# A change to a kernel

A Trainium2 kernel in raw Bass. Each change is traced through the code before it is run; then its result is given, and at the end why.

## The inputs

From the reference program:

~~~python
D_MODEL = 1024
BATCH = 1
SEQ = 512
DEPTH = 1
MIX_WIDTH = D_MODEL
MOBA_WIDTH = MIX_WIDTH // 2
MOBA_HEAD_DIM = 64
MOBA_HEADS = MOBA_WIDTH // MOBA_HEAD_DIM
MOBA_BLOCK = 256
MOBA_TOPK = 3
QUERY_CHUNK = 128
GDN_WIDTH = MIX_WIDTH - MOBA_WIDTH
GDN_HEAD_DIM = 128
GDN_HEADS = GDN_WIDTH // GDN_HEAD_DIM
GDN_CONV = 4
GDN_CHUNK = 64
IN_SPLITS = (MOBA_WIDTH,) * 4 + (GDN_WIDTH,) * 4 + (GDN_HEADS, GDN_HEADS)
IN_WIDTH = sum(IN_SPLITS)
RMS_EPS = 1e-6
NEG_INF = -1e30
A_HEADS = 4
A_DK = 128
A_DV = 128
A_CHUNK = 64
A_QK_W = A_HEADS * A_DK
A_V_W = A_HEADS * A_DV
B_HEADS = 8
B_KV_GROUPS = 2
B_HPG = B_HEADS // B_KV_GROUPS
B_HEAD_DIM = 64
B_Q_W = B_HEADS * B_HEAD_DIM
B_KV_W = B_KV_GROUPS * B_HEAD_DIM
CMP_LEN = 32
CMP_STRIDE = 16
CMP_HIDDEN = 256
SEL_LEN = 64
SEL_TOPK = 16
WINDOW = 512
Q_BLOCK = 128
FORCE_SCORE = 1e4
NEG = -1e30
ROPE_THETA = 500000.0
ROT_DIM = B_HEAD_DIM // 4
D_FF = 4 * D_MODEL
EPS = 1e-6
N_IN = int(sum(IN_SIZES))
def setup_inputs(seed=0):
    out = dict(first_inputs(seed))
    for name, value in second_inputs(seed + 1).items():
        if name != "x":
            out[name + "_2"] = value
    return out
def setup_inputs(seed=0):
    import zlib
    import numpy as np
    out = dict(_drawn_inputs(seed))
    spreads = {}
    factors = {'norm1_g_2': 5.4,
     'lb_param_2': 2.814,
     'hgrn_norm_g_2': 8.0,
     'cmp_pe_k_2': 8.0,
     'cmp_pe_v_2': 38.128,
     'cmp_w1_k_2': 2.87,
     'cmp_w2_k_2': 2.875,
     'norm2_g_2': 14.184,
     'final_g_2': 7.791}
    for name, (base, spread) in spreads.items():
        noise = np.random.default_rng([zlib.crc32(name.encode()), seed]).standard_normal(out[name].shape)
        drawn = base * np.exp(spread * noise) if base else spread * noise
        out[name] = __import__('jax').numpy.asarray(drawn.astype(out[name].dtype))
    for name, factor in factors.items():
        out[name] = (out[name] * factor).astype(out[name].dtype)
    return out
~~~

## The kernel

This version passes the check below. Parts that the changes do not touch are left out, as marked.

~~~python
from contextlib import ExitStack
import numpy as np
import concourse.bass as bass
from concourse import mybir
F32 = mybir.dt.float32
F32R = mybir.dt.float32r
I32 = mybir.dt.int32
ALU = mybir.AluOpType
ACT = mybir.ActivationFunctionType
AX = mybir.AxisListType.X
P = 128
T = 512
NT = T // P
D = 1024
KD = D // P
# ... lines 16 to 18 left out
H1, DH = 8, 64
HG, DG = 4, 128
N_CMP, CMP_C = 31, 32
# ... lines 22 to 116 left out
def two_blocks(nc, units, consts, params, x, w_ba, norm_post, final_g, positions, pe_kv, w1_kv, w2_kv, out):
# ... lines 118 to 120 left out
    def sb(name, shape, dtype, at):
        return nc.alloc_sbuf_tensor_at(name, shape, dtype, offset=base + int(at * KB))
    with ctx:
# ... lines 124 to 128 left out
        SMALL = sb("small", [P, 384], F32, 14.5)
# ... lines 130 to 141 left out
        ident = const("ident")
# ... lines 143 to 175 left out
        aux = [nc.alloc_psum_tensor(f"aux{b}", [P, NC], F32) for b in range(4)]
# ... lines 177 to 190 left out
        flip_lo = sem("flip_lo")
# ... lines 192 to 210 left out
        def split_product(pe, bank, first_operand, second_operand, start, stop):
            (ah, al), (bh, bl) = first_operand, second_operand
            nc.tensor.matmul(bank, ah, bh, start=start, stop=False)
            nc.tensor.matmul(bank, ah, bl, start=False, stop=False)
            return nc.tensor.matmul(bank, al, bh, start=False, stop=stop)
        def weight_piece(pe, unit, j, b, k0, hi, lo, slab, first, last, tokens_out, halves=(0, 1)):
# ... lines 217 to 221 left out
            for kk in halves:
                k = k0 + kk
                cols = slice(b * P, (b + 1) * P)
# ... lines 225 to 246 left out
            def fill(n):
                end = min(at[0] + int(2 * n), 8 * units)
                while at[0] < end:
                    p, half = divmod(at[0], 2)
                    j, b = divmod(p, 4)
                    halves = (0, 1) if half == 0 and at[0] + 2 <= end else (half,)
                    weight_piece(pe, unit + j, j, b, 2 * j, hi, lo, slab, j == 0, j == units - 1, tokens_out, halves)
                    at[0] += len(halves)
# ... lines 255 to 260 left out
        def flip_chunk(pe, source, k, n):
            if n >= 4:
                pe.wait_ge(flip_lo, n - 3)
                pe.wait_ge(flip_hi, n - 3)
            for t in range(NT):
                done = nc.tensor.transpose(aux[k % 4][:, t * P:(t + 1) * P], source(t, k), ident)
            done.then_inc(flipped, 1)
        def flip_on_tensor(pe, source, chunks, count):
            for k in range(chunks):
                flip_chunk(pe, source, k, count + k)
        def residual_chunk(t, k):
            return X[:, t, k * P:(k + 1) * P]
        def weight_unit(pe, unit, j, hi, lo, slab, tokens_out, count):
            pe.wait_ge(flip_lo, count + 2 * j + 2)
            for b in range(4):
                weight_piece(pe, unit + j, j, b, 2 * j, hi, lo, slab, j == 0, j == UPS - 1, tokens_out)
        def opening_slab(pe, unit, slab, tokens_out, count, chunk_ready, rows):
# ... lines 278 to 280 left out
            pe.wait_ge(flip_lo, count + 2)
# ... lines 282 to 288 left out
            pe.wait_ge(flip_lo, count + KD)
            pe.wait_ge(consts_in, 16)
            pe.wait_ge(diag_ready, rows + 1)
            nc.tensor.matmul(aux[0][:], const("ones"), diag[:], start=True, stop=True).then_inc(row_summed, 1)
            weight_unit(pe, unit, 3, ht_hi, ht_lo, slab, tokens_out, count)
        def flip_hi_part(act, hi, chunks, count, weight, first=0):
            for k in range(first, chunks):
                act.wait_ge(flipped, count + k + 1)
                nc.scalar.activation(hi[:, k], aux[k % 4][:], ACT.Copy, scale=weight(k)).then_inc(flip_hi, 1)
        def flip_lo_chunk(eng, hi, lo, k, count, weight):
            eng.wait_ge(flip_hi, count + k + 1)
            nc.vector.scalar_tensor_tensor(out=lo[:, k], in0=aux[k % 4][:], scalar=weight(k),
                                           in1=hi[:, k].bitcast(F32), op0=ALU.mult,
                                           op1=ALU.subtract).then_inc(flip_lo, 1)
# ... lines 303 to 307 left out
        FLIP_A, FLIP_B = FLIP2 + KD, FLIP2 + KD + 4
# ... lines 309 to 318 left out
        def rstd_diagonal(step):
            for t in range(NT):
                done = nc.vector.tensor_scalar(diag[:, t * P:(t + 1) * P], ident, rstd[:, t:t + 1], None, ALU.mult)
# ... lines 322 to 324 left out
        def rstd_row(eng, rows):
            eng.wait_ge(row_summed, rows + 1)
            nc.vector.tensor_copy(R[:], aux[0][:]).then_inc(row_ready, 1)
            eng.wait_ge(row_ready, rows + 1)
        def small(a, n):
            return SMALL[:, a:a + n]
        ff_scale = small(348, 4)
        ss, rstd, tmp4 = small(0, 4), small(4, 4), small(8, 4)
        beta, gcol, ba, rkq, ssq = small(16, 16), small(32, 16), small(48, 32), small(80, 32), small(112, 32)
        eg, egl, dl, c_bk = small(144, 16), small(160, 16), small(176, 16), small(192, 16)
        c_kbg, c_kdec, c_rq = small(208, 16), small(224, 16), small(240, 16)
        half_ss, eps_col, deviation = small(340, 8), small(365, 1), small(366, 4)
        go_ss, go_rs, t32, nega = small(272, 16), small(288, 16), small(304, 32), small(336, 4)
        nmin, psum_, rs8 = small(0, 16), small(48, 16), small(80, 16)
# ... lines 339 to 353 left out
        def attention_on_tensor(pe, first, steps, B, score, values, fill):
            def scores(n):
# ... lines 356 to 363 left out
                score(n, B.scores[n % B.ring][:, :w], slice(t * P, (t + 1) * P), w).then_inc(scored, 1)
            def flip(n):
# ... lines 366 to 368 left out
                for j in range(n % NT + 1):
                    done = nc.tensor.transpose(B.flips[n % len(B.flips)][:, j * P:(j + 1) * P],
                                               B.pr[:, n % B.ring, j * P:(j + 1) * P], ident)
                done.then_inc(probs_flipped, 1)
            def weigh(n):
# ... lines 374 to 377 left out
                for j in range(t + 1):
                    done = nc.tensor.matmul(B.values[n % len(B.values)][:, :DH],
# ... lines 380 to 391 left out
        def attention_on_scalar(act, first, steps, B, beside):
            def move(n):
                w = (n % NT + 1) * P
                act.wait_ge(probs_flipped, first + n + 1)
                nc.scalar.activation(B.pt[:, n % 2, :w], B.flips[n % len(B.flips)][:, :w],
                                     ACT.Copy).then_inc(probs_out, 1)
            for n in range(steps + B.lag):
                if n < steps:
# ... lines 400 to 403 left out
                    nc.scalar.activation(B.pr[:, n % B.ring, :w], B.pr[:, n % B.ring, :w], ACT.Exp,
                                         scale=-1.0, bias=nmin[:, m:m + 1],
# ... lines 406 to 409 left out
        def attention_on_vector(eng, first, steps, B, step, stage, parts, opened, bias, gate, result, beside):
# ... lines 411 to 416 left out
            def negate(n):
# ... lines 418 to 422 left out
                nc.vector.tensor_tensor_reduce(
                    out=B.pr[:, n % B.ring, :w], in0=B.scores[n % B.ring][:, :w], in1=bias(n)[:, T - w:],
                    scale=1.0, scalar=3.0e38, op0=ALU.add, op1=ALU.min,
                    accum_out=nmin[:, m:m + 1]).then_inc(biased, 1)
            def finish(n):
# ... lines 428 to 435 left out
                nc.vector.scalar_tensor_tensor(out=result(n), in0=B.values[n % len(B.values)][:, :DH],
# ... lines 437 to 456 left out
        on = {n: sem(n) for n in names}
        def as_heads(bank):
            return bank[:].rearrange("p (h t) -> p h t", h=HG)
        def as_blocks(bank, rows=slice(0, P)):
            return bank[rows, 0:HG * DH].rearrange("p (h t) -> p h t", h=HG)
# ... lines 462 to 470 left out
        PB2 = sb("feature_major_2", [P, 16, T], F32, 96)
        PA2 = sb("token_major_2", [P, 3, NT, NC], F32, 128)
        VH, AG, VSW = PA2[:, 0], PA2[:, 1], PA2[:, 2]
# ... lines 474 to 480 left out
        rope_t = sb("rope_temp", [P, 2, T], F32, 194)
        pos = sb("positions_sb", [P, T], I32, 202)
        ks2 = sb("k_split_2", [P, 2, 2, T], F32R, 160)
        kt2 = sb("k_turned_2", [P, 2, 2, T], F32R, 136)
        kc2 = sb("cmp_tokens", [P, 2, 2, T], F32, 198)
        xc = sb("cmp_blocks", [P, 2, 2, 8, 2, CMP_C], F32, 176)
        w1 = sb("cmp_w1", [P, 2, 8, 256], F32, 96)
# ... lines 488 to 493 stand in the diff
        vcz = sb("cmp_values", [P, 2, 4, DH], F32, 134)
        lc = sb("cmp_logits", [P, NT, 8, CMP_C], F32, 184)
        pc = sb("cmp_probs", [P, NT, 8, CMP_C], F32, 188)
        pct = sb("cmp_probs_t", [P, NT, 2, P], F32, 192)
        q_st2 = [sb("q_split_even", [P, 2, T], F32R, 168), sb("q_split_odd", [P, 2, T], F32R, 128)]
        pr2 = sb("probs_2", [P, 2, T], F32, 172)
        pt2 = sb("probs_t_2", [P, 2, T], F32, 176)
        branch_banks = Banks([aux[0], aux[1]], [aux[2]], [aux[3]], pr2, pt2)
        gate_a = sb("gate_tanh_a", [P, 8, T], F32, 96)
# ... lines 503 to 511 left out
        last_y = [small(352 + t, 1) for t in range(NT)]
        c1, c2, h_ss, h_rs = small(16, 4), small(20, 4), small(32, 16), small(48, 16)
        neg_c1, decs = small(28, 4), (small(24, 4), small(12, 4))
        mn16, sm16 = small(64, 16), small(80, 16)
        names2 = ("x2_squares lb_in lb_tanh lb_done h_am gate_th h_th h_lf h_b h_exps h_tail h_et "
                 "h_kl h_ktflip h_ktm h_attn h_kv h_states h_o h_oa h_summed rot_ready rot_used roped "
                 "cmp_moved cmp_blocks hid_out hid4_ready cmp_kv cmp_z c_scores c_shift c_exp c_probs "
                 "c_flip k_split_2 c_flip_out c_values c_out sine m_merged mt_hi_s mt_lo_s x3_squares "
                 "square_s ffhi_s fflo_s x4_squares final_s final_n last_scale trig_in gate_tanh v_scaled g_silu ya_ready hid_zero ").split()
        for n in names2:
            on[n] = sem(n)
        pos_in, fin_in, pe_in, w2_in = sem("pos_in"), sem("fin_in"), sem("pe_in"), sem("w2_in")
        keys_turned = sem("keys_turned")
        w1_in = [sem(f"w1_in{j}") for j in range(2)]
        w1_used = sem("w1_used")
        CHUNKS = HG_CHUNK
        def chunked(buf):
# ... lines 529 to 535 stand in the diff
            nc.tensor.matmul(bank[:], const("rope_swap"), PB2[:, ch], start=True, stop=True)\
                .then_inc(on["rot_ready"], 1)
        def hgrn_head_on_tensor(pe, h, fill):
            KD, KT, QL, KL = (HB[f"{n}{h % 2}"] for n in ("KD", "KT", "QL", "KL"))
            fill(4)
            if h == 3:
                pe.wait_ge(on["rot_used"], 4)
# ... lines 543 to 545 left out
            for t in range(NT):
                done = nc.tensor.transpose(aux[0][:, t * P:(t + 1) * P], KL[:, t * P:(t + 1) * P], ident)
# ... lines 548 to 550 left out
            for t in range(NT):
                a, m, z = t * P, t * P + CHUNKS, (t + 1) * P
                qd = PB2[:, h]
# ... lines 554 to 581 left out
        def pe_second(pe):
            pe.wait_ge(flip_hi, FLIP2 - 2)
            pe.wait_ge(flip_lo, FLIP2 - 2)
            for t in range(NT):
                pe.wait_ge(on["post_done"], t + 1)
                for k in range(2):
                    done = nc.tensor.transpose(aux[k][:, t * P:(t + 1) * P], residual_chunk(t, k), ident)
# ... lines 589 to 591 left out
            pe.wait_ge(flip_lo, FLIP2 + 2)
# ... lines 593 to 600 left out
            pe.wait_ge(flip_lo, FLIP2 + 4)
# ... lines 602 to 605 left out
            pe.wait_ge(flip_lo, FLIP2 + 6)
            fill(4)
            pe.wait_ge(flip_lo, FLIP2 + 8)
# ... lines 609 to 612 left out
            weight_slab(pe, U_B2 + UPS, ht_hi, ht_lo, SLAB_B2 + 1, False)
            weight_slab(pe, U_AI, ht_hi, ht_lo, SLAB_AI, True)
            for b in range(4):
                pe.wait_ge(acc_out[b], SLAB_Q2)
            for h in range(HG):
                hgrn_head_on_tensor(pe, h, slab_in_pieces(pe, h * UPS + U_Q2, ht_hi, ht_lo, h + SLAB_Q2, h >= 2))
            fill = slab_in_pieces(pe, U_GATE, ht_hi, ht_lo, SLAB_GATE, False)
# ... lines 620 to 671 stand in the diff
                                                   pc[:, 2 * a + t, 4 * g:4 * g + 4], ident)
                done.then_inc(on["c_flip"], 1)
            for t in range(NT):
                pe.wait_ge(on["c_flip_out"], t // 2 + 1)
                if t >= 2:
                    pe.wait_ge(on["c_out"], t - 1)
                for g in range(2):
                    done = nc.tensor.matmul(aux[t % 2][:, g * 256:(g + 1) * 256], pct[:, t, g], vcz[:, g],
# ... lines 680 to 683 left out
            def branch_fill(n):
                for p in range(pieces_by(n - 1), pieces_by(n)):
                    if p < 48:
                        gates[p // 16](1)
                    else:
                        halves[(p - 48) // 8](1)
            def branch_values(n, j):
                a = n // STEPS * P + n // NT % 2 * DH
                return VSW[:, j, a:a + DH]
            def branch_score(n, bank, tokens, w):
                branch, group = n // STEPS, n // NT % 2
                q = q_st2[n // 8 % 2][:, group, tokens]
                nc.tensor.matmul(bank, q, ks2[:, branch, group, :w], start=True, stop=False)
                return nc.tensor.matmul(bank, q, kt2[:, branch, group, :w], start=False, stop=True)
# ... lines 698 to 700 left out
            flip_on_tensor(pe, lambda t, k: YB[:, t, k * P:(k + 1) * P], 4, FLIP_B)
            with pe.Fori(0, 2) as s:
                weight_slab(pe, s * 2 + (U_BR + 4), yb_hi, yb_lo, s + (SLAB_BR + 2), False, units=2,
                            operand=(flip_lo, FLIP_B))
# ... lines 705 to 738 left out
        def hgrn_exps_on_scalar(act, h):
# ... lines 740 to 745 left out
            nc.scalar.activation(HB[f"KD{h % 2}"][:], HB["B"][:], ACT.Exp, scale=-1.0).then_inc(on["h_exps"], 1)
# ... lines 747 to 749 left out
        def hgrn_head_on_scalar(act, h):
            act.wait_ge(on["h_ktflip"], h + 1)
            nc.scalar.activation(HB["KTM"][:], aux[0][:], ACT.Copy).then_inc(on["h_ktm"], 1)
            act.wait_ge(on["h_o"], h + 1)
            nc.scalar.activation(OA[:, :, h], aux[3][:].rearrange("p (t d) -> p t d", t=NT),
                                 ACT.Copy).then_inc(on["h_oa"], 1)
# ... lines 756 to 758 left out
        def act_second(act):
# ... lines 760 to 771 left out
            nc.scalar.activation(deviation, ss, ACT.Sqrt, scale=1.0 / D,
                                 bias=eps_col).then_inc(on["x2_squares"], 1)
            act.wait_ge(on["lb_in"], 1)
            nc.scalar.activation(c1, c1, ACT.Tanh, scale=0.5).then_inc(on["lb_tanh"], 1)
            for b in range(4):
                act.wait_ge(acc_out[b], SLAB_AI)
            nc.scalar.activation(PB2[:, 4:8], PB2[:, 4:8], ACT.Tanh, scale=0.5).then_inc(on["h_th"], 1)
            act.wait_ge(on["h_th"], 1)
            act.wait_ge(on["lb_done"], 1)
            for h in range(HG):
                nc.scalar.activation(LF[:, h], PB2[:, 4 + h], ACT.Ln, scale=c1[:, h:h + 1],
# ... lines 783 to 785 left out
            for b in range(4):
                wait_bank(act, b, SLAB_AI, U_AI + UPS - 1)
                nc.scalar.activation(VH[:, b], acc[b][:], ACT.Copy, scale=rstd[:, b:b + 1]).then_inc(acc_out[b], 1)
            act.wait_ge(on["trig_in"], 1)
            nc.scalar.activation(rope[:], rope[:], ACT.Sin).then_inc(on["sine"], 1)
            def move_tokens(kv, ch):
                for g in range(2):
                    src = PB2[g * DH:(g + 1) * DH, ch]
                    act.dma_start(kc2[0:DH, kv, g], src).then_inc(on["cmp_moved"], 16)
                    act.dma_start(kc2[DH:P, kv, g, 0:T - 1], src[:, 1:T]).then_inc(on["cmp_moved"], 16)
            for h in range(HG):
# ... lines 797 to 799 left out
                for b in range(4):
                    wait_bank(act, b, h + SLAB_Q2, h * UPS + (U_Q2 + UPS - 1))
                    if h >= 2:
                        nc.scalar.activation(PA2[:, h - 1, b], acc[b][:], ACT.Copy,
                                             scale=rstd[:, b:b + 1]).then_inc(acc_out[b], 1)
                    else:
                        nc.scalar.activation(PB2[:, h * 4 + (8 + b)], acc[b][:], ACT.Copy).then_inc(acc_out[b], 1)
# ... lines 807 to 810 left out
                    move_tokens(1, 15)
            for b in range(4):
                act.wait_ge(acc_out[b], SLAB_GATE)
            for ab in range(2):
                act.dma_start(w1[:, ab].rearrange("p a b -> p (a b)"), w1_kv[0, ab]).then_inc(w1_in[ab], 16)
            act.dma_start(pe[:].rearrange("p a b -> p (a b)"), pe_kv).then_inc(pe_in, 16)
            act.dma_start(w2[:].rearrange("p a b c -> p (a b c)"), w2_kv).then_inc(w2_in, 16)
# ... lines 818 to 823 stand in the diff
                        act.wait_ge(w1_used, ab + 1)
# ... lines 825 to 836 stand in the diff
                    flip_hi_part(act, ya_hi, 4, FLIP_A, lambda k: param("hgrn_norm"))
                    act.wait_ge(on["k_split_2"], 2)
                    act.dma_start(kt2[0:DH].bitcast(F32), ks2[DH:P].bitcast(F32)).then_inc(keys_turned, 16)
                    act.dma_start(kt2[DH:P].bitcast(F32), ks2[0:DH].bitcast(F32)).then_inc(keys_turned, 16)
            for a in range(2):
                half = slice(2 * a, 2 * a + 2)
                act.wait_ge(on["c_shift"], a + 1)
                nc.scalar.activation(pc[:, half], lc[:, half], ACT.Exp).then_inc(on["c_exp"], 1)
            for a in range(2):
                half = slice(2 * a, 2 * a + 2)
                act.wait_ge(on["c_flip"], a + 1)
                nc.scalar.activation(pct[:, half].rearrange("p t g q -> p (t g q)"), aux[2 + a][:],
                                     ACT.Copy).then_inc(on["c_flip_out"], 1)
            for t in range(NT):
                act.wait_ge(on["c_values"], t + 1)
                nc.scalar.activation(YB[:, t], aux[t % 2][:], ACT.Copy).then_inc(on["c_out"], 1)
            def gates_tanh(n, gate, at):
                for b in range(4):
                    act.wait_ge(acc_out[b], SLAB_GATE + n + 1)
                nc.scalar.activation(gate[:, at:at + 4], gate[:, at:at + 4], ACT.Tanh,
                                     scale=0.5).then_inc(on["gate_tanh"], 1)
            gates_tanh(0, gate_a, 0)
            def gates_beside(n):
                slab = pieces_by(n - 5) // 16
                if slab in (1, 2, 3) and pieces_by(n - 6) < 16 * slab:
                    gates_tanh(slab, *((gate_a, 4), (gate_b, 0), (gate_b, 4))[slab - 1])
            attention_on_scalar(act, SELECTED, 2 * STEPS, branch_banks, gates_beside)
            flip_hi_part(act, yb_hi, 4, FLIP_B, lambda k: 1.0)
            with act.Fori(0, 2) as s:
                for b in range(4):
                    act.wait_ge(on["m_merged"], s * 4 + (b + 1))
                    nc.scalar.activation(mt_hi[:, s * 4 + b], gate_b[:, s * 4 + b], ACT.Copy, scale=0.5)\
# ... lines 869 to 874 left out
            with act.Fori(0, FF_HALVES) as f:
                with act.Fori(0, FF1_SLABS) as i:
# ... lines 877 to 880 left out
                    for b in range(4):
                        act.wait_ge(on["square_s"], f * 16 + i * 4 + (b + 1))
                        nc.scalar.activation(ff_hi[:, i * 4 + b], ff_s[:, b], ACT.Copy).then_inc(on["ffhi_s"], 1)
            act.dma_start(fin_w[:], final_g).then_inc(fin_in, 16)
            nc.scalar.activation(small(364, 1), rstd[:, 0:1], ACT.Sqrt, scale=0.0)
# ... lines 886 to 890 left out
            def first_half_scaled(t):
                act.wait_ge(on["last_scale"], t + 1)
                nc.scalar.activation(xn[:, t, 0:NC], xn[:, t, 0:NC], ACT.Copy,
                                     scale=last_y[t]).then_inc(on["final_s"], 1)
            for t in range(NT):
                squares_of_half(0, t)
            for t in range(NT):
                squares_of_half(1, t)
                nc.scalar.activation(deviation[:, t:t + 1], half_ss[:, 4 + t:5 + t], ACT.Sqrt, scale=1.0 / D,
# ... lines 900 to 904 left out
        def dve_second(eng, step):
            V = nc.vector
            def mean_root(squares):
                eng.wait_ge(squares, NT)
                step(V.tensor_scalar(ss, ss, 1.0 / D, EPS, ALU.mult, ALU.add))
                rsqrt(step, ss, rstd, tmp4)
# ... lines 911 to 933 left out
            step(V.reciprocal(rstd, deviation))
            rstd_diagonal(step)
            rstd_row(eng, 1)
            def feature_slab_out(i):
                for b in range(4):
                    wait_bank(eng, b, i + SLAB_B2, i * UPS + (U_B2 + UPS - 1))
                    V.tensor_tensor(PB2[:, i * 4 + b], acc[b][:], R[:], ALU.mult).then_inc(acc_out[b], 1)
# ... lines 941 to 955 left out
            def rotary(bank, n):
                ch, turned = ROPED[n], rope_t[:, n % 2]
                eng.wait_ge(on["rot_ready"], n + 1)
                V.tensor_tensor(turned, bank[:], rope[:, 1], ALU.mult).then_inc(on["rot_used"], 1)
                step(V.tensor_tensor(PB2[:, ch], PB2[:, ch], rope[:, 0], ALU.mult))
                eng.wait_ge(on["rot_used"], n + 2)
                V.tensor_tensor(PB2[:, ch], PB2[:, ch], turned, ALU.add).then_inc(on["roped"], 1)
                eng.wait_ge(on["roped"], n + 1)
            def hgrn_gates_on_vector(h):
                B, E, KD, KT, QL, KL = HB["B"], HB["E"], *(HB[f"{n}{h % 2}"] for n in ("KD", "KT", "QL", "KL"))
                q, k, dec = PB2[:, h], PB2[:, 4 + h], decs[h % 2]
# ... lines 967 to 988 left out
                end = slice(CHUNKS - 1, CHUNKS)
# ... lines 990 to 996 left out
            def hgrn_head_on_vector(h):
                one, dec = slice(h, h + 1), decs[h % 2]
# ... lines 999 to 1022 left out
            for h in range(HG):
# ... lines 1024 to 1030 left out
                if h == 2:
                    for b in range(4):
                        eng.wait_ge(acc_out[b], SLAB_Q2 + 2)
                    V.tensor_tensor(PB2[:, 15], PB2[:, 15], R[:], ALU.mult).then_inc(on["v_scaled"], 1)
# ... lines 1035 to 1037 left out
            rotary(aux[0], N_ROPED - 1)
            V.memset(hid[:], 0.0).then_inc(on["hid_zero"], 1)
            step(V.memset(kcz[:], 0.0))
# ... lines 1041 to 1043 left out
            halves_of = (slice(0, DH), slice(DH, P))
            for g in range(2):
                step(V.tensor_copy(ks2[halves_of[g], :, g], PB2[halves_of[g], 13:15]))
            for g in range(2):
                V.tensor_tensor(ks2[halves_of[1 - g], :, g], PB2[halves_of[g], 13:15],
# ... lines 1049 to 1052 left out
            for kv in range(2):
                tokens = kc2[:, kv].rearrange("p g (c l two) -> p l (g c) two", l=8, two=2)[:, :, :, 0]
                for ab in range(2):
                    done = V.tensor_tensor(
                        xc[:, kv, ab].rearrange("p l g c -> p l (g c)"), tokens,
                        pe[:, kv, 8 * ab:8 * ab + 8].unsqueeze(2).to_broadcast([P, 8, 2 * CMP_C]), ALU.add)
                    if ab == 0:
                        step(done)
                done.then_inc(on["cmp_blocks"], 1)
            eng.wait_ge(on["g_silu"], 1)
            for t in range(NT):
                step(V.tensor_tensor(OA[:, t], OA[:, t], spread(h_rs[:, t * HG:(t + 1) * HG], DG), ALU.mult))
                step(V.tensor_tensor(AG[:, t], AG[:, t], OA[:, t].rearrange("p h d -> p (h d)"), ALU.mult))
            V.memset(vcz[:], 0.0).then_inc(on["ya_ready"], 1)
            eng.wait_ge(on["ya_ready"], 1)
            flip_lo_part(eng, ya_hi, ya_lo, 4, FLIP_A, lambda k: param("hgrn_norm"))
# ... lines 1069 to 1097 stand in the diff
            def per_row(column):
                return column.rearrange("p (t h) -> p t h", t=2)
            def each_column(column):
                return per_row(column).unsqueeze(3).to_broadcast([P, 2, 8, CMP_C])
            for a in range(2):
                half = slice(2 * a, 2 * a + 2)
                eng.wait_ge(on["c_scores"], a + 1)
                for t in range(2):
                    step(V.scalar_tensor_tensor(
                        out=lc[:, 2 * a + t], in0=aux[a][:].rearrange("p (t h c) -> p t h c", t=2, h=8)[:, t],
                        scalar=-DH ** -0.5, in1=tables_of("cmp_hide", a)[:, t], op0=ALU.mult, op1=ALU.add))
# ... lines 1109 to 1111 left out
            for a in range(2):
                half = slice(2 * a, 2 * a + 2)
                eng.wait_ge(on["c_exp"], a + 1)
                step(V.tensor_tensor(pc[:, half], pc[:, half], tables_of("cmp_keep", a), ALU.mult))
                step(V.tensor_reduce(per_row(sm16), pc[:, half], AX, ALU.add))
                step(V.tensor_scalar(sm16, sm16, 1e-30, None, ALU.max))
                step(V.reciprocal(sm16, sm16))
# ... lines 1119 to 1124 stand in the diff
                if part < 2:
                    return V.tensor_scalar(both[own, g], q[own], -DH ** -0.5, None, ALU.mult)
                return V.scalar_tensor_tensor(out=both[other, g], in0=q[own], scalar=-DH ** -0.5,
                                              in1=both[own, g].bitcast(F32), op0=ALU.mult, op1=ALU.subtract)
            for part in range(3):
                step(branch_stage(0, part))
            branch_stage(0, 3).then_inc(q_staged, 1)
            eng.wait_ge(on["c_out"], NT)
            def branch_a_out(s, b):
                if s == 0 and b == 0:
                    eng.wait_ge(on["gate_tanh"], 2)
                chunk = gate_a[:, s * 4 + b]
# ... lines 1137 to 1139 left out
            def banks_beside(n):
                for p in range(pieces_by(n - 3), pieces_by(n - 2)):
                    slab, at = divmod(p, 16)
                    half, part = divmod(p - 48, 8)
                    if slab < 3 and at >= 12:
                        scale_gate(slab + 1, at - 12, *((gate_a, 4), (gate_b, 0), (gate_b, 4))[slab])
# ... lines 1146 to 1149 left out
            def branch_gate(n):
                a = branch_head(n) * 3 + 1 + n // STEPS
                return sg[:, n % NT, a:a + 1]
            def branch_result(n):
                a = branch_head(n) * DH
                return YB[:, n % NT, a:a + DH]
# ... lines 1156 to 1165 left out
            with eng.Fori(0, 2) as s:
                for b in range(4):
# ... lines 1168 to 1172 left out
                    V.tensor_tensor(both, gate_a[:, s * 4 + b], TM[:, b % 2], ALU.add).then_inc(on["m_merged"], 1)
# ... lines 1174 to 1176 left out
            def add_to_residual(slab, last_unit, n, scale=None):
                for b in range(4):
                    wait_bank(eng, b, slab, last_unit)
                    cols = X[:, b, n * NC:(n + 1) * NC] if isinstance(n, int) else X[:, b, bass.ts(n, NC)]
                    if scale is None:
                        V.tensor_tensor(cols, cols, acc[b][:], ALU.add).then_inc(acc_out[b], 1)
                    else:
                        V.scalar_tensor_tensor(out=cols, in0=acc[b][:], scalar=scale[:, b:b + 1], in1=cols,
# ... lines 1185 to 1190 left out
            step(V.tensor_tensor(ff_scale, rstd, rstd, ALU.mult))
# ... lines 1192 to 1209 left out
            new = slice(NC, D)
# ... lines 1211 to 1227 left out
        def sp_rest(sp):
            rows = out.rearrange("(t p) d -> p t d", p=P)
            for t in range(NT):
# ... lines 1231 to 1235 left out
                sp.dma_start(rows[:, t], xn[:, t]).then_inc(stored, 16)
# ... lines 1237 to 1239 left out
        def _(sp):
            rows = x.rearrange("(t p) d -> p t d", p=P)
            def columns_in(q):
                cols = slice(q * 2 * P, (q + 1) * 2 * P)
                sp.dma_start(X[:, :, cols], rows[:, :, cols]).then_inc(x_in[q], 16)
# ... lines 1245 to 1266 left out
            for pair in range(4):
                sp.wait_ge(on["k_split_1"], pair + 1)
                turned = others_turned if pair else first_turned
                sp.dma_start(kt1[0:DH, pair].bitcast(F32), ks1[DH:P, pair].bitcast(F32)).then_inc(turned, 16)
                sp.dma_start(kt1[DH:P, pair].bitcast(F32), ks1[0:DH, pair].bitcast(F32)).then_inc(turned, 16)
# ... lines 1272 to 1274 left out
        def _(pool):
            def split(unit, i, j, reused, pieces):
# ... lines 1277 to 1285 left out
                else:
                    for kk in range(2):
                        for first in (0, NC // 2):
                            cols = slice(first, first + NC // 2)
# ... lines 1290 to 1320 left out
        def delta_tile_on_tensor(pe, n, fill):
            def per_head(bank, left, right, start=True, stop=True):
                for h in range(HG):
                    done = nc.tensor.matmul(bank[:, h * P:(h + 1) * P], left(h), right(h), start=start, stop=stop)
# ... lines 1325 to 1335 left out
            def per_block(bank, left, right):
                for h in range(HG):
                    for rows in blocks:
                        done = nc.tensor.matmul(bank[rows, h * DH:(h + 1) * DH], left[rows, h], right[rows, h],
# ... lines 1340 to 1342 left out
            for h in range(HG):
                for rows in blocks:
                    done = nc.tensor.matmul(aux[0][rows, h * DH:(h + 1) * DH], G["UB"][rows, h], ident[rows, rows],
# ... lines 1346 to 1362 left out
            for h in range(HG):
                done = nc.tensor.matmul(aux[1][lower, h * DH:(h + 1) * DH], G["CROSS"][upper, h], G["TB"][upper, h],
# ... lines 1365 to 1369 left out
            for h in range(HG):
                done = nc.tensor.matmul(aux[3][upper, h * DH:(h + 1) * DH], G["XS"][lower, h], G["U"][lower, h, DH:P],
# ... lines 1372 to 1393 left out
        def _(pe):
# ... lines 1395 to 1403 left out
            def flip_convolved(first, last):
                for n in range(first, last):
# ... lines 1406 to 1408 left out
                    for t in range(NT):
                        done = nc.tensor.transpose(aux[n % 2][:, t * P:(t + 1) * P],
                                                   PB[:, n, t * P:(t + 1) * P], ident)
# ... lines 1412 to 1457 left out
        def delta_tile_on_scalar(act, n, beside_root):
# ... lines 1459 to 1464 left out
            nc.scalar.activation(G["TB"][:], as_blocks(aux[0]), ACT.Copy).then_inc(on["t0_out"], 1)
            for m in range(6):
                rows = slice(0, P) if m < 5 else blocks[1]
                act.wait_ge(on["x_ready"], n * 6 + m + 1)
                nc.scalar.activation(G["XS"][rows], as_blocks(aux[1], rows), ACT.Copy).then_inc(on["x_out"], 1)
            act.wait_ge(on["wt_ready"], n + 1)
            nc.scalar.activation(G["WN"][:], aux[0][:], ACT.Copy, scale=-1.0).then_inc(on["wn_out"], 1)
            act.wait_ge(on["vn_ready"], n + 1)
            nc.scalar.activation(G["VN"][:], aux[1][:], ACT.Copy).then_inc(on["vn_out"], 1)
        @block.scalar
        def _(act):
# ... lines 1476 to 1491 left out
            def tokens_of(n):
# ... lines 1493 to 1497 left out
                elif n < 8:
                    nc.scalar.activation(sq[:, n - 4], aux[n % 2][:], ACT.Square).then_inc(on["g_square"], 1)
                    nc.scalar.activation(KM[:, n - 4], aux[n % 2][:], ACT.Copy).then_inc(on["g_copy"], 1)
                else:
                    nc.scalar.activation(VM[:, n - 8], aux[n % 2][:], ACT.Copy).then_inc(on["g_copy"], 1)
# ... lines 1503 to 1513 left out
            nc.scalar.activation(ba_row[0:8], aux[2][0:8, :], ACT.Copy).then_inc(on["ba_row_out"], 1)
# ... lines 1515 to 1519 left out
            nc.scalar.activation(heads(beta), bv[:, :, 0:4], ACT.Tanh, scale=0.5).then_inc(on["ba_tanh"], 1)
            nc.scalar.activation(nega, param("a_log", 0, HG), ACT.Exp).then_inc(on["ba_tanh"], 1)
            nc.scalar.activation(t32[:, 0:16], t32[:, 0:16], ACT.Exp, scale=-1.0).then_inc(on["ba_exps"], 1)
# ... lines 1523 to 1533 left out
            for b in range(4):
                wait_bank(act, b, SLAB_DZ, U_DZ + UPS - 1)
                nc.scalar.activation(DZ[:, b], acc[b][:], ACT.Copy, scale=rstd[:, b:b + 1]).then_inc(acc_out[b], 1)
# ... lines 1537 to 1540 left out
            def tile_on_scalar(n, by_token, beside_root=lambda: None):
                delta_tile_on_scalar(act, n, beside_root)
                for b in range(4):
                    wait_bank(act, b, n + SLAB_Q1, n * UPS + (U_Q1 + UPS - 1))
                    if by_token:
                        nc.scalar.activation(PA[:, n + -2, b], acc[b][:], ACT.Copy,
                                             scale=rstd[:, b:b + 1]).then_inc(acc_out[b], 1)
                    else:
                        nc.scalar.activation(PB[:, n * 4 + (12 + b)], acc[b][:], ACT.Copy).then_inc(acc_out[b], 1)
# ... lines 1550 to 1580 left out
        def _(eng):
# ... lines 1582 to 1813 left out
            for t in range(NT):
# ... lines 1815 to 1817 left out
                V.reciprocal(rstd[:, t:t + 1], deviation[:, t:t + 1]).then_inc(acc_out[t], 1)
# ... lines 1819 to 1827 left out
def kernel(**inputs):
# ... lines 1829 to 1833 left out
    kv = w2[:, 2560:3328]
# ... lines 1835 to 1863 left out
    w1 = np.stack([a["cmp_w1_k_2"][0], a["cmp_w1_v_2"][0]]).reshape(2, 2, 8, P, 256).transpose(0, 1, 3, 2, 4)
# ... lines 1865 to 1886 left out
~~~

## The check

Each version is built for the chip and then run in the instruction-level simulator with its race detector on. The run must end, and the outputs must be finite and agree with the reference within bounds. A version can fail by a data race, a semaphore race, a deadlock, NaN or inf, wrong values, a read of memory that it has not written, or a refusal by the build. The simulator fills memory that was never written with NaN and refuses most reads of bytes that still belong to an earlier tile.

## Change 1, to the kernel above

~~~diff
--- before.py
+++ after.py
@@ -488,6 +488,9 @@
         w2 = sb("cmp_w2", [P, 2, 2, P], F32, 128)
         hid4 = sb("cmp_hidden_4", [P, 2, 2, 4, CMP_C], F32, 130)
         hid = sb("cmp_hidden", [P, 2, 2, 2, CMP_C], F32, 132)
+        hraw = [sb("cmp_hidden_rows_k", [P, P], F32, 198), sb("cmp_hidden_rows_v", [P, P], F32, 204)]
+        hid_rows = [slice(hh * DH, hh * DH + 2 * N_CMP) for hh in range(2)]
+        hid_bank = [aux[2], aux[1]]
         pe = sb("cmp_positions", [P, 2, 16], F32, 133)
         kcz = sb("cmp_keys", [P, 2, CMP_C], F32, 133.25)
         sg = sb("branch_gates", [P, NT, N_GATE], F32, 133.5)
@@ -529,7 +532,7 @@
             return buf[:].rearrange("p (t c s) -> p t c s", c=2, s=CHUNKS)
         ROPED = (12, 13, 14, 8, 9, 10, 11)
         N_ROPED = len(ROPED)
-        GATES_AHEAD, SPARED = 7, 9
+        GATES_AHEAD, SPARED = 9, 7
         def pieces_by(n):
             return GATES_AHEAD if n < 0 else min(GATES_AHEAD + n + 1 - (n + 1) // SPARED, 64)
         def rotate(pe, bank, ch):
@@ -620,52 +623,68 @@
             fill(1)
             pe.wait_ge(on["rot_used"], N_ROPED)
             rotate(pe, aux[0], ROPED[-1])
-            fill(10)
-            for kv in range(2):
-                pe.wait_ge(on["cmp_blocks"], kv + 1)
-                if kv:
-                    pe.wait_ge(on["rot_used"], N_ROPED + 1)
+            fill(12)
+            def hidden_products(kv):
                 for ab in range(2):
                     pe.wait_ge(w1_in[ab], 16 * (kv + 1))
-                    for hh in range(2):
-                        for lp in range(8):
-                            bank = aux[2 * (1 - kv) + hh]
-                            o = bank[:, 0:2 * CMP_C].rearrange("p (g c) -> p g c", g=2)[:, :, 0:N_CMP]
-                            done = nc.tensor.matmul(o, w1[:, ab, lp, hh * P:(hh + 1) * P],
+                    for lp in range(8):
+                        for hh in range(2):
+                            done = nc.tensor.matmul(hid_bank[kv][hid_rows[hh], 0:P],
                                                     xc[:, kv, ab, lp, :, ab:ab + N_CMP],
+                                                    w1[:, ab, lp, hh * P:(hh + 1) * P],
                                                     start=ab == 0 and lp == 0, stop=ab == 1 and lp == 7)
                     done.then_inc(w1_used, 1)
-                if kv == 0:
-                    fill(4)
-                    pe.wait_ge(on["ya_ready"], 1)
-                    pe.wait_ge(on["hid_out"], 1)
-                    flip_on_tensor(pe, lambda t, k: AG[:, t, k * P:(k + 1) * P], 4, FLIP_A)
-                    fill(1)
-                    pe.wait_ge(flip_lo, FLIP_A + 2)
-            pe.wait_ge(flip_lo, FLIP_A + 4)
+            def hidden_flip(kv):
+                pe.wait_ge(on["hid_out"], 2 * kv + 1)
+                for hh in range(2):
+                    rows, first = hid_rows[hh], P + hh * 2 * N_CMP
+                    done = nc.tensor.transpose(hid_bank[kv][:, first:first + 2 * N_CMP], hraw[kv][rows],
+                                               ident[rows, rows])
+                done.then_inc(w1_used, 1)
+            pe.wait_ge(on["cmp_blocks"], 1)
+            hidden_products(0)
+            fill(1)
+            hidden_flip(0)
+            fill(2)
+            pe.wait_ge(on["ya_ready"], 1)
+            pe.wait_ge(on["hid_out"], 2)
+            flip_on_tensor(pe, lambda t, k: AG[:, t, k * P:(k + 1) * P], 4, FLIP_A)
+            pe.wait_ge(on["cmp_blocks"], 2)
+            pe.wait_ge(on["rot_used"], N_ROPED + 1)
+            pe.wait_ge(flip_lo, FLIP_A + 2)
+            hidden_products(1)
+            pe.wait_ge(flip_lo, FLIP_A + 3)
             pe.wait_ge(w2_in, 16)
             for hh in range(2):
                 done = nc.tensor.matmul(aux[2][:, 0:2 * CMP_C], w2[:, 0, hh], hid[:, 0, hh], start=hh == 0,
                                         stop=hh == 1)
+            done.then_inc(on["cmp_kv"], 1)
             gates = [slab_in_pieces(pe, U_GATE + UPS * n, ht_hi, ht_lo, SLAB_GATE + n, False)
                      for n in range(1, GATE_SLABS)]
-            gates[0](2)
+            gates[0](1)
+            hidden_flip(1)
+            pe.wait_ge(flip_lo, FLIP_A + 4)
+            pe.wait_ge(on["cmp_z"], 1)
+            for t in range(NT):
+                for c in range(4):
+                    if t == 2 and c == 0:
+                        pe.wait_ge(on["hid_out"], 4)
+                    o = aux[t // 2][:].rearrange("p (t g c k) -> p t c g k", t=2, g=2, c=4)[:, t % 2, c]
+                    done = nc.tensor.matmul(o, PB2[:, 8 + c, t * P:(t + 1) * P], kcz[:], start=True, stop=True)
+                if t % 2:
+                    done.then_inc(on["c_scores"], 1)
             pe.wait_ge(on["hid4_ready"], 1)
             for g in range(2):
                 for hh in range(2):
                     done = nc.tensor.matmul(aux[3][:, g * DH:(g + 1) * DH], hid4[:, hh, g], w2[:, 1, hh, 0:DH],
                                             start=hh == 0, stop=hh == 1)
             done.then_inc(on["cmp_kv"], 1)
-            pe.wait_ge(on["cmp_z"], 1)
-            for t in range(NT):
-                for c in range(4):
-                    o = aux[t // 2][:].rearrange("p (t g c k) -> p t c g k", t=2, g=2, c=4)[:, t % 2, c]
-                    done = nc.tensor.matmul(o, PB2[:, 8 + c, t * P:(t + 1) * P], kcz[:], start=True, stop=True)
-                if t % 2:
-                    done.then_inc(on["c_scores"], 1)
             gates[0](GATES_AHEAD - 2)
             for a in range(2):
                 pe.wait_ge(on["c_probs"], a + 1)
+                if a:
+                    gates[0](1)
+                    pe.wait_ge(on["cmp_z"], 2)
                 for t in range(2):
                     for g in range(2):
                         done = nc.tensor.transpose(aux[2 + a][:, (2 * t + g) * P:(2 * t + g + 1) * P],
@@ -818,6 +837,7 @@
             nc.scalar.activation(AG, AG, ACT.Silu).then_inc(on["g_silu"], 1)
             nc.scalar.activation(sg[:], VSW[:, :, 2 * P:2 * P + N_GATE], ACT.Tanh, scale=0.5)\
                 .then_inc(on["gate_th"], 1)
+            nc.scalar.activation(small(364, 1), rstd[:, 0:1], ACT.Gelu_apprx_tanh, scale=0.0)
             for kv in range(2):
                 if kv == 0:
                     for ab in range(2):
@@ -825,12 +845,17 @@
                         act.dma_start(w1[:, ab].rearrange("p a b -> p (a b)"), w1_kv[1, ab])\
                             .then_inc(w1_in[ab], 16)
                 else:
-                    act.wait_ge(w1_used, 4)
+                    act.wait_ge(w1_used, 5)
                 act.wait_ge(on["hid_zero"], 1)
                 for hh in range(2):
+                    done = nc.scalar.activation(hraw[kv][hid_rows[hh]], hid_bank[kv][hid_rows[hh], 0:P], ACT.Copy)
+                done.then_inc(on["hid_out"], 1)
+                act.wait_ge(w1_used, 3 * kv + 3)
+                for hh in range(2):
+                    first = P + hh * 2 * N_CMP
                     done = nc.scalar.activation(
                         hid[:, kv, hh, :, 0:N_CMP],
-                        aux[2 * (1 - kv) + hh][:, 0:2 * CMP_C].rearrange("p (g c) -> p g c", g=2)[:, :, 0:N_CMP],
+                        hid_bank[kv][:, first:first + 2 * N_CMP].rearrange("p (g c) -> p g c", g=2),
                         ACT.Gelu_apprx_tanh)
                 done.then_inc(on["hid_out"], 1)
                 if kv == 0:
@@ -1069,29 +1094,32 @@
             def scale_gate(n, b, gate, at):
                 wait_bank(eng, b, SLAB_GATE + n, U_GATE + UPS * n + UPS - 1)
                 V.tensor_tensor(gate[:, at + b], acc[b][:], R[:], ALU.mult).then_inc(acc_out[b], 1)
-            eng.wait_ge(w1_used, 3)
-            for b in range(2):
+            eng.wait_ge(w1_used, 4)
+            for b in range(4):
                 scale_gate(0, b, gate_a, 0)
-            eng.wait_ge(on["hid_out"], 2)
+            eng.wait_ge(on["cmp_kv"], 1)
+            for g in range(2):
+                rows = slice(g * DH, (g + 1) * DH)
+                done = V.tensor_copy(kcz[rows, g], aux[2][rows, g * CMP_C:(g + 1) * CMP_C])
+                if g == 0:
+                    step(done)
+            done.then_inc(on["cmp_z"], 1)
+            eng.wait_ge(on["gate_th"], 1)
+            step(V.tensor_scalar(sg[:], sg[:], 0.5, 0.5, ALU.mult, ALU.add))
+            eng.wait_ge(on["hid_out"], 4)
             for hh in range(2):
                 done = V.tensor_copy(hid4[:, hh], hid[:, 1, hh].unsqueeze(2).to_broadcast([P, 2, 4, CMP_C]))
                 if hh == 0:
                     step(done)
             done.then_inc(on["hid4_ready"], 1)
-            eng.wait_ge(on["gate_th"], 1)
-            step(V.tensor_scalar(sg[:], sg[:], 0.5, 0.5, ALU.mult, ALU.add))
-            eng.wait_ge(on["cmp_kv"], 1)
-            for g in range(2):
-                rows = slice(g * DH, (g + 1) * DH)
-                step(V.tensor_copy(kcz[rows, g], aux[2][rows, g * CMP_C:(g + 1) * CMP_C]))
-            for h in range(4):
-                rows = slice(h * CMP_C, (h + 1) * CMP_C)
-                done = V.tensor_copy(vcz[rows, :, h], aux[3][rows, 0:2 * DH].rearrange("p (g d) -> p g d", g=2))
-                if h < 3:
-                    step(done)
-            done.then_inc(on["cmp_z"], 1)
-            for b in range(2, 4):
-                scale_gate(0, b, gate_a, 0)
+            def values_four_times():
+                eng.wait_ge(on["cmp_kv"], 2)
+                for h in range(4):
+                    rows = slice(h * CMP_C, (h + 1) * CMP_C)
+                    done = V.tensor_copy(vcz[rows, :, h], aux[3][rows, 0:2 * DH].rearrange("p (g d) -> p g d", g=2))
+                    if h < 3:
+                        step(done)
+                done.then_inc(on["cmp_z"], 1)
             def tables_of(name, a):
                 table = const(name)[:, 2 * a * CMP_C:2 * (a + 1) * CMP_C].rearrange("p (t c) -> p t c", t=2)
                 return table.unsqueeze(2).to_broadcast([P, 2, 8, CMP_C])
@@ -1119,6 +1147,8 @@
                 step(V.tensor_tensor(per_row(sm16), per_row(sm16),
                                      sg[:, half].rearrange("p t (h b) -> p t h b", b=3)[:, :, :, 0], ALU.mult))
                 V.tensor_tensor(pc[:, half], pc[:, half], each_column(sm16), ALU.mult).then_inc(on["c_probs"], 1)
+                if a == 0:
+                    values_four_times()
             def branch_stage(pair, part):
                 g, q, both = part % 2, PB2[:, 8 + pair % 4], q_st2[pair % 2]
                 own, other = halves_of[g], halves_of[1 - g]
~~~

### Trace

1. Hunks in order.
   - Buffers: `hraw` adds two [P,P] F32 tiles at 198 and 204 KB; `hid_rows` = 0:62 and 64:126; `hid_bank` = aux[2], aux[1].
   - `GATES_AHEAD, SPARED` go from 7, 9 to 9, 7.
   - PE: the hidden products swap operands, `hidden_flip` transposes back, the K scores precede the V product, and fills are redistributed. Semaphores: `w1_used`, `hid_out`, `cmp_kv`, `cmp_z`.
   - Scalar: a dummy Gelu into `small(364, 1)`.
   - Scalar: copies into `hraw`, then Gelu from columns 128.. of `hid_bank`.
   - Vector: four gate chunks after `w1_used` 4, `kcz` early, and `vcz` in `values_four_times`, called after the first `c_probs`.

2. Does `hraw` clobber live data? `kc2` is 2·2·512·4 = 8192 B, 198 to 206 KB. Its kv 0 half is 198–202 and its kv 1 half 202–206. `hraw[0]` (198–198.5) is written after `w1_used` 2. The products behind that wait for `cmp_blocks` 1, which the second `xc` add for kv 0 raises, and the first add was stepped. `hraw[1]` (204–204.5) is written after `w1_used` 5, behind `cmp_blocks` 2. `pos` ends at 204 and `rope_t` at 198. The declarations of `ya_hi`, `ya_lo` and some tables are left out, so overlap with those cannot be formed. The printed tiles are clear.

3. Shapes of the products. Stationary `xc[:, kv, ab, lp, :, ab:ab + N_CMP]` is [128, 2, 31], 62 columns. Moving `w1` is [128, 128]. Output is 62 partitions at 0 or 64, columns 0:128. Token row is g·31+c. All operands are F32 in SBUF, output in PSUM.
   Two accumulation groups are open in one bank. Does hh=1's `start` clear hh=0's bits? The Trainium skill's PSUM page gives the zero region as the bank times the written quadrants: 62 rows at 0 round to quadrants 0–1, 62 rows at 64 to quadrants 2–3. Disjoint, so the interleaving lp=0/hh=0, lp=0/hh=1, … lp=7/hh=1 is sound.

4. The turn back. `hraw[kv][rows]` is [62, 128], `ident[rows, rows]` is a 62×62 identity, output [128, 62] at columns 128:190 and 190:252. Rows 62, 63, 126 and 127 of `hraw` are never written and never read. Clearing written-bits does not erase data, and the raw products have been copied out anyway. Scalar reads `first:first + 62` as (g c), matching g·31+c, and the hidden unit is on the partition as `hid` wants. F32 transposes avoid the narrow-write rule.
   One real concern: hh=0 uses row tile 0 and hh=1 row tile 64, both writing all partitions of one bank with no wait between. The skill's PSUM page says different row tiles must not write one bank × quadrant at the same time. Program order on the queue is stated for start and completion, yet concurrent row tiles are the named exception. Whether the check models this is not visible. The columns are disjoint, so an address race is absent. This stays open as the riskiest point.

5. `w1_used` by hand: products(0) gives 1, 2; flip(0) 3; products(1) 4, 5; flip(1) 6. Scalar for kv 0 waits 1 and 2 in the reload loop, copies `hraw`, raises `hid_out` to 1, waits 3, applies Gelu, raises it to 2. For kv 1: waits 5, raises to 3, waits 3·1+3 = 6, raises to 4. `hidden_flip` waits 2·kv+1 = 1 and 3. Every read and write alternates through a wait. Each final increment sits on the last of an in-order pair.

6. Gate chunks over `w1`. `gate_a` and `w1` both begin at 96 KB. Chunks 0–3 are 8 KB, 96–104, exactly `w1[:, 0]`. Is ab=0 finished for kv 1? `eng.wait_ge(w1_used, 4)` is products(1), ab=0. Nothing written reaches ab=1. Closed.

7. Bank reuse on PE. Before the four flips: `hid_out` 2 frees aux[2], and `ya_ready` follows the last rotary read of aux[0]. products(1) writes aux[1] after `flip_lo` FLIP_A+2, so chunk 1 is read. The K product writes aux[2] after FLIP_A+3, chunk 2. The lo pass waits for the hi pass, so both readers are done. `hid[:, 0]` is complete at `hid_out` 2. Scores write aux[0] for t=0,1; at t=2 `hid_out` 4 guards aux[1], where Gelu was reading. V writes aux[3] after FLIP_A+4.
   Transposes of `pc`: a=0 into aux[2], whose `kcz` read ended at `cmp_z` 1; a=1 into aux[3] after `pe.wait_ge(on["cmp_z"], 2)`, the end of the `vcz` copies. The value products therefore also see `vcz` complete.

8. Could the new order cycle? Vector waits `w1_used` 4, `cmp_kv` 1, `gate_th`, `hid_out` 4, then `c_scores`. PE after products(1) gives `cmp_kv` 1 with no vector wait beyond the flips. `gates[0](1)` needs bank 0's `acc_out` from `scale_gate(0, 0)`, reachable at `w1_used` 4. flip(1) needs `hid_out` 3, from Scalar after `w1_used` 5. `cmp_z` 1 needs only `cmp_kv` 1. Scores follow, `hid_out` 4 comes from flip(1), `hid4_ready` follows it, then `cmp_kv` 2. Vector, after `c_probs` 1, waits `cmp_kv` 2, which PE issues without needing `c_probs`. PE then waits `c_probs` 2 and `cmp_z` 2, both later on Vector in that order. No cycle.

9. Piece totals. Slab 0: the changed fills were 10+4+1 = 15 and are now 12+1+2 = 15. `gates[0]`: 1+7+1 = 9 = `GATES_AHEAD`. `pieces_by` starts at 9; at n=6 it is 9+7−1 = 15; at n=63, with `STEPS` taken as 32 (8 heads × 4 tiles), 9+64−9 = 64. Its increment is 0 or 1. Piece 16 reuses the bank of piece 12. Vector drains a piece two steps after PE issues it, four pieces take at least four steps, so PE is not caught waiting for a drain that needs its own later score. Scalar's threshold test works from the same function. Closed.

10. Dummy Gelu: `rstd` was already read by Scalar as a scale, and `nmin`, which overlaps it, is next written in the attention, after `c_out`. `small(364, 1)` is a one-column scratch on the same engine. `sg` is scaled after `gate_th` and before the first probability multiply, with a step. `hid` column 31 stays zero from the memset behind `hid_zero`, and `hid4` copies it after `hid_out` 4. `q_st2[1]` (128–132) overlaps `w2` and `hid4`, but stage 0 writes the 168 tile, after the V product has been consumed through `cmp_z` 2.

11. Weighing. Semaphore counts, banks, layouts and piece totals all close. The remaining risks are the two row tiles writing one bank back to back in `hidden_flip`, and left-out buffers near 204 KB. The riskiest new SBUF write is `hraw` over `kc2`, closed by the `cmp_blocks` waits before each product group. The forecast is a pass, with a bank conflict as the main alternative.

Verdict before the run: it passes the check (chance of passing: 75 in 100).

### Result

The version was refused by the build.

~~~text
AssertionError: matmul: the stationary operand (lhsT) lowers to [[2048, 128], [32, 2], [1, 31]], which must be a [K, M] pattern with exactly one free dimension (got 3 dims including the partition dim); slice or rearrange lhsT so its free dims merge (the compiler back end: "RHS AP can only have one free dimension")
  line 1423, in two_blocks: @block.tensor
  line 1487, in _: pe_second(pe)
  line 645, in pe_second: hidden_products(0)
  line 632, in hidden_products: done = nc.tensor.matmul(hid_bank[kv][hid_rows[hh], 0:P],
~~~

## Trying a fix

The build refuses the first call of `hidden_products(0)`: the stationary operand lowers to [[2048, 128], [32, 2], [1, 31]]. The 128 partitions are followed by two free dimensions, where only one is allowed. Change 1 moved `xc[:, kv, ab, lp, :, ab:ab + N_CMP]` from the moving side, which accepted it, to the stationary side. Its two groups start 32 columns apart but supply 31 each, so they cannot merge. Step 3 of the trace counted 62 columns and missed this rule. A repair needs one contiguous run per product: flat columns `ab` to `ab + 62`, 63 in all, with token row g·32+c. Row 31 is a filler. The rows, turned columns and Gelu's view must follow that pitch. One product per group would put the second group at partition 31, off the 32-partition grid.

~~~diff
--- before.py
+++ after.py
@@ -490,5 +490,5 @@
         hid = sb("cmp_hidden", [P, 2, 2, 2, CMP_C], F32, 132)
         hraw = [sb("cmp_hidden_rows_k", [P, P], F32, 198), sb("cmp_hidden_rows_v", [P, P], F32, 204)]
-        hid_rows = [slice(hh * DH, hh * DH + 2 * N_CMP) for hh in range(2)]
+        hid_rows = [slice(hh * DH, hh * DH + 2 * CMP_C - 1) for hh in range(2)]
         hid_bank = [aux[2], aux[1]]
         pe = sb("cmp_positions", [P, 2, 16], F32, 133)
@@ -631,5 +631,5 @@
                         for hh in range(2):
                             done = nc.tensor.matmul(hid_bank[kv][hid_rows[hh], 0:P],
-                                                    xc[:, kv, ab, lp, :, ab:ab + N_CMP],
+                                                    xc[:, kv, ab, lp].rearrange("p g c -> p (g c)")[:, ab:ab + 2 * CMP_C - 1],
                                                     w1[:, ab, lp, hh * P:(hh + 1) * P],
                                                     start=ab == 0 and lp == 0, stop=ab == 1 and lp == 7)
@@ -638,6 +638,6 @@
                 pe.wait_ge(on["hid_out"], 2 * kv + 1)
                 for hh in range(2):
-                    rows, first = hid_rows[hh], P + hh * 2 * N_CMP
-                    done = nc.tensor.transpose(hid_bank[kv][:, first:first + 2 * N_CMP], hraw[kv][rows],
+                    rows, first = hid_rows[hh], P + hh * 2 * CMP_C
+                    done = nc.tensor.transpose(hid_bank[kv][:, first:first + 2 * CMP_C - 1], hraw[kv][rows],
                                                ident[rows, rows])
                 done.then_inc(w1_used, 1)
@@ -853,8 +853,8 @@
                 act.wait_ge(w1_used, 3 * kv + 3)
                 for hh in range(2):
-                    first = P + hh * 2 * N_CMP
+                    first = P + hh * 2 * CMP_C
                     done = nc.scalar.activation(
                         hid[:, kv, hh, :, 0:N_CMP],
-                        hid_bank[kv][:, first:first + 2 * N_CMP].rearrange("p (g c) -> p g c", g=2),
+                        hid_bank[kv][:, first:first + 2 * CMP_C].rearrange("p (g c) -> p g c", g=2)[:, :, 0:N_CMP],
                         ACT.Gelu_apprx_tanh)
                 done.then_inc(on["hid_out"], 1)
~~~

The 63 columns merge into one free dimension. Both adds into `xc` write all 32 columns of each group, so the filler row is finite, and Gelu takes only c = 0 to 30. The turned columns occupy 128 to 190 and 192 to 254, inside the bank. The product rows stay within quadrants 0–1 and 2–3. Semaphore counts are unchanged. What remains is the two row tiles of `hidden_flip` writing one bank, and faults the refusal hid; a pass is still likelier. Chance of passing: 72 in 100.

The patched version failed with a data race.

~~~text
PsumBankConflict: PSUM bank conflict (core 0): PE WRITE(aux2) and the earlier PE WRITE(aux2) both use PSUM bank 6, partitions 0-31, and nothing orders them: the earlier instruction is PE instruction #2940 and engine PE is only synchronized with PE instructions through #2933. PSUM collision: two Tensor Engine matmuls from different row tiles (stationary operands at SBUF partitions 0 and 64, tiling mode 64x128) write the same PSUM bank quadrant (partitions 0-127 and 0-127) without ordering. The PE array runs different row tiles of one tiling mode concurrently; on trn2 this is NRT error 1004 (PSUM_COLLISION) at 4 or more fp32 columns per matmul and silently wrong sums at 1-2 columns. Order the two with a semaphore wait, or put them on different banks. (neuron-cc's scheduler fences such pairs, in a pass concourse does not run; Tile serializes the accesses to each PSUM bank.)
[cut]
~~~

### A second try, on top of the first

The build now accepts the product, so the first fault is gone and another that it hid shows. PE instruction #2940 and a later one both write `aux2`, bank 6, and PE is synchronized only through #2933. `hidden_flip` takes `hraw[kv]` from partitions 0 and 64, two row tiles in mode 64x128, and both transposes write partitions 0-127. Their disjoint columns do not help, and `w1_used` rises only after the second. This is the risk that step 4 left open. The second transpose must wait for the first to complete, for both values of `kv`; no spare bank is shown. An increment on each transpose supplies that without another semaphore. `w1_used` then runs: products 1 and 2, flip 3 and 4, products 5 and 6, flip 7 and 8.

~~~diff
--- before.py
+++ after.py
@@ -641,5 +641,7 @@
                     done = nc.tensor.transpose(hid_bank[kv][:, first:first + 2 * CMP_C - 1], hraw[kv][rows],
                                                ident[rows, rows])
-                done.then_inc(w1_used, 1)
+                    done.then_inc(w1_used, 1)
+                    if hh == 0:
+                        pe.wait_ge(w1_used, 4 * kv + 3)
             pe.wait_ge(on["cmp_blocks"], 1)
             hidden_products(0)
@@ -846,10 +848,10 @@
                             .then_inc(w1_in[ab], 16)
                 else:
-                    act.wait_ge(w1_used, 5)
+                    act.wait_ge(w1_used, 6)
                 act.wait_ge(on["hid_zero"], 1)
                 for hh in range(2):
                     done = nc.scalar.activation(hraw[kv][hid_rows[hh]], hid_bank[kv][hid_rows[hh], 0:P], ACT.Copy)
                 done.then_inc(on["hid_out"], 1)
-                act.wait_ge(w1_used, 3 * kv + 3)
+                act.wait_ge(w1_used, 4 * kv + 4)
                 for hh in range(2):
                     first = P + hh * 2 * CMP_C
@@ -1095,5 +1097,5 @@
                 wait_bank(eng, b, SLAB_GATE + n, U_GATE + UPS * n + UPS - 1)
                 V.tensor_tensor(gate[:, at + b], acc[b][:], R[:], ALU.mult).then_inc(acc_out[b], 1)
-            eng.wait_ge(w1_used, 4)
+            eng.wait_ge(w1_used, 5)
             for b in range(4):
                 scale_gate(0, b, gate_a, 0)
~~~

PE waits at 3 and 7, counts its own first transpose has just raised, so the pair is ordered and no cycle arises. Scalar's copy for kv 1 waits 6 and its Gelus 4 and 8; Vector waits 5, the end of the ab = 0 products that still read `w1[:, 0]`. The reload waits of 1 and 2 stand. The message was cut and the run had stopped there, so a later fault in the reordered scores or gates may still show. Chance of passing: 77 in 100.

The patched version passed the check.

The run confirms both repairs together: the 63-column operand builds, and the two transposes are ordered in the simulator; the patched version was not run on a chip. The patch cures both faults.

One reason in the first try is false: "One product per group would put the second group at partition 31". At a pitch of 32 it could start at partition 32 or 96. The second try's "no spare bank is shown" is false for `kv` = 0: the removed line `bank = aux[2 * (1 - kv) + hh]` put the K halves in `aux[2]` and `aux[3]`, and the flips that next write `aux[3]` come after `hid_out` 2.

## Why change 1 failed

The first rule comes from the build's message: a stationary operand has exactly one free dimension. Before the change, `w1[:, ab, lp, hh * P:(hh + 1) * P]`, a single run of 128, stood there.

The second comes from the Trainium skill's PSUM page: TensorE writes from different row tiles of one tiling mode into one bank and quadrant need ordering. The old code wrote each half already turned, so no such pair existed.

On a chip. The build refuses this version, so no program exists and nothing reaches a chip.

The trace in hindsight. Step 3 went wrong. It wrote "Stationary `xc[:, kv, ab, lp, :, ab:ab + N_CMP]` is [128, 2, 31], 62 columns" and passed on to memory and dtype without forming the steps. The declaration `xc = sb("cmp_blocks", [P, 2, 2, 8, 2, CMP_C], F32, 176)` already gives them.

Step 4 named the second fault rightly, both row tiles and the missing wait, but left it open because "Whether the check models this is not visible". The first repaired run showed that the check does. The build had stopped before that point. Step 11 ranked the hazard as a risk but still forecast a pass, resting on "layouts" that had not been tested against the stationary operand's form, and on "banks" although step 4 had left one open.

Step 8 also gives a wrong order: Vector raises `cmp_z` 2 in `values_four_times`, called when `a == 0`, and only then reaches `c_probs` 2. Its finding of no cycle does not depend on that order.

To carry over. When a change swaps matmul operands, write out the step and count of each free dimension of the new stationary operand: a slice of 31 from rows of 32 over two groups does not merge into one free dimension. Check separately that TensorE writes from different row tiles of one tiling mode into one bank and quadrant are ordered, for example by a wait or an explicit drain, or avoided, for example by different banks.
